# A change to a kernel

A Trainium2 kernel in raw Bass. Each change is traced through the code before it is run; then its result is given, and at the end why.

## The inputs

From the reference program:

~~~python
D_MODEL = 1024
BATCH = 1
SEQ = 4096
DEPTH = 1
CHUNK = 64
D_MIX = D_MODEL
D_SSM = D_MIX // 2
SSM_GROUP = 16
SSM_GROUPS = D_SSM // SSM_GROUP
SSM_STATE = 64
D_ATTN = D_MIX - D_SSM
HEAD_DIM = 64
N_Q_HEADS = D_ATTN // HEAD_DIM
N_KV_HEADS = 2
Q_PER_KV = N_Q_HEADS // N_KV_HEADS
WINDOW = 128
WINDOW_CHUNKS = WINDOW // CHUNK
NUM_BUCKETS = 32
MAX_DISTANCE = 128
RMS_EPS = 1e-6
NEG_INF = -1e30
KV_WIDTH = N_KV_HEADS * HEAD_DIM
SPLITS = (D_SSM, 2 * D_SSM, 2 * D_SSM + D_ATTN, 2 * D_SSM + D_ATTN + KV_WIDTH, 2 * D_SSM + D_ATTN + 2 * KV_WIDTH)
D_IN = 2 * D_SSM + D_ATTN + 2 * KV_WIDTH + D_ATTN
kernel_name = "hymba_s5_swa_sink_hybrid"
_drawn_inputs = setup_inputs
def setup_inputs(seed: int = 0) -> dict:
    key = jax.random.key(seed)
    ks = jax.random.split(key, 18)
    f32 = jnp.float32
    nrm = lambda k, shp, sc: jax.random.normal(k, shp, f32) * sc
    x = jax.random.normal(ks[0], (BATCH, SEQ, D_MODEL), f32)
    norm_g = 1.0 + nrm(ks[1], (DEPTH, D_MODEL), 0.02)
    w_in = nrm(ks[2], (DEPTH, D_MODEL, D_IN), D_MODEL ** -0.5)
    ssm_lambda_re = -0.5 + nrm(ks[3], (DEPTH, SSM_GROUPS, SSM_STATE), 0.01)
    ssm_lambda_im = (jnp.pi * jnp.arange(SSM_STATE, dtype=f32))[None, None, :] + nrm(ks[4], (DEPTH, SSM_GROUPS, SSM_STATE), 0.01)
    ssm_log_dt = jax.random.uniform(ks[5], (DEPTH, SSM_GROUPS), f32, math.log(1e-3), math.log(1e-1))
    ssm_b_re = nrm(ks[6], (DEPTH, SSM_GROUPS, SSM_STATE, SSM_GROUP), (2 * SSM_GROUP) ** -0.5)
    ssm_b_im = nrm(ks[7], (DEPTH, SSM_GROUPS, SSM_STATE, SSM_GROUP), (2 * SSM_GROUP) ** -0.5)
    ssm_c_re = nrm(ks[8], (DEPTH, SSM_GROUPS, SSM_GROUP, SSM_STATE), SSM_STATE ** -0.5)
    ssm_c_im = nrm(ks[9], (DEPTH, SSM_GROUPS, SSM_GROUP, SSM_STATE), SSM_STATE ** -0.5)
    ssm_d = nrm(ks[10], (DEPTH, D_SSM), 1.0)
    ssm_glu_w = nrm(ks[11], (DEPTH, D_SSM, D_SSM), D_SSM ** -0.5)
    ssm_glu_b = nrm(ks[12], (DEPTH, D_SSM), 0.01)
    attn_sinks = nrm(ks[13], (DEPTH, N_Q_HEADS), 0.5)
    rel_bias = nrm(ks[14], (NUM_BUCKETS, N_Q_HEADS), 0.1)
    w_out = nrm(ks[15], (DEPTH, D_MIX, D_MODEL), D_MIX ** -0.5)
    final_norm_g = 1.0 + nrm(ks[16], (D_MODEL,), 0.02)
    return {"x": x, "norm_g": norm_g, "w_in": w_in,
            "ssm_lambda_re": ssm_lambda_re, "ssm_lambda_im": ssm_lambda_im, "ssm_log_dt": ssm_log_dt,
            "ssm_b_re": ssm_b_re, "ssm_b_im": ssm_b_im, "ssm_c_re": ssm_c_re, "ssm_c_im": ssm_c_im,
            "ssm_d": ssm_d, "ssm_glu_w": ssm_glu_w, "ssm_glu_b": ssm_glu_b,
            "attn_sinks": attn_sinks, "rel_bias": rel_bias, "w_out": w_out, "final_norm_g": final_norm_g}
def setup_inputs(seed=0):
    import zlib
    import numpy as np
    out = dict(_drawn_inputs(seed))
    spreads = {}
    factors = {'norm_g': 8.0,
     'ssm_lambda_re': 64.0,
     'ssm_lambda_im': 32.072,
     'ssm_log_dt': 33.352,
     'ssm_b_re': 45.496,
     'ssm_b_im': 45.56,
     'ssm_c_re': 45.312,
     'ssm_c_im': 45.736,
     'ssm_glu_b': 64.0,
     'attn_sinks': 8.0,
     'rel_bias': 8.0,
     'final_norm_g': 8.198}
    for name, (base, spread) in spreads.items():
        noise = np.random.default_rng([zlib.crc32(name.encode()), seed]).standard_normal(out[name].shape)
        drawn = base * np.exp(spread * noise) if base else spread * noise
        out[name] = __import__('jax').numpy.asarray(drawn.astype(out[name].dtype))
    for name, factor in factors.items():
        out[name] = (out[name] * factor).astype(out[name].dtype)
    return out
~~~

## The kernel

This version passes the check below. Parts that the changes do not touch are left out, as marked.

~~~python
import math
from contextlib import ExitStack
import numpy as np
import concourse.bass as bass
from concourse import mybir
F32 = mybir.dt.float32
F16 = mybir.dt.float16
I32 = mybir.dt.int32
ALU = mybir.AluOpType
ACT = mybir.ActivationFunctionType
AX = mybir.AxisListType.X
ABSMAX = bass.bass_isa.ReduceOp.absmax
ds = bass.ds
P = 128
SEQ, D = 4096, 1024
KT = D // P
D_SSM, GROUP, STATE = 512, 16, 64
GROUPS = D_SSM // GROUP
HEADS, HD = 8, 64
CHUNK = 64
BUCKETS, MAX_DISTANCE = 32, 128
EPS = 1e-6
NEG_INF = -1e30
D_IN = 2304
U0, GS0, Q0, K0, V0, GA0 = 0, 512, 1024, 1536, 1664, 1792
STEP = P // GROUP
NCH = SEQ // STEP
LINE = 192
# ... lines 29 to 42 left out
class Chain:
    def __init__(self, eng, sem, base=0):
        self.eng, self.sem, self.base, self.n = eng, sem, base, 0
    def link(self, ins):
        self.n += 1
        ins.then_inc(self.sem, 1)
        self.eng.wait_ge(self.sem, self.base + self.n)
class Layer:
# ... lines 51 to 53 left out
        self.ws = d("ws", [GROUPS, P, 5 * P])
        self.lines = d("lines", [HEADS, CHUNK, LINE])
        self.u_rows = d("u_rows", [SEQ, D_SSM])
        self.q_t = d("q_t", [P, SEQ // CHUNK, 4, CHUNK])
        self.k_t = d("k_t", [P, CHUNK + SEQ])
        self.v_rows = d("v_rows", [CHUNK + SEQ, P])
        self.gs_t = d("gs_t", [4, P, SEQ])
        self.ga_t = d("ga_t", [4, P, SEQ])
        self.y_t = d("y_t", [D_SSM, STEP, NCH])
    def sb(self, ctx, name, shape, dt=F32):
        return ctx.enter_context(self.nc.sbuf_tensor(f"{self.stage}_{name}", shape, dt))
    def ps(self, ctx, name, shape, dt=F32):
        return ctx.enter_context(self.nc.psum_tensor(f"{self.stage}_{name}", shape, dt))
    def sem(self, ctx, *names):
        got = [ctx.enter_context(self.nc.semaphore(f"{self.stage}_{n}")) for n in names]
        return got if len(got) > 1 else got[0]
    def build(self):
        self.stage = "all"
        with ExitStack() as ctx:
            self.ident = self.sb(ctx, "ident", [P, P])
            self.theta_hi = self.sb(ctx, "theta_hi", [P, GROUPS])
            self.theta_lo = self.sb(ctx, "theta_lo", [P, GROUPS])
            self.rho = self.sb(ctx, "rho", [P, GROUPS])
            self.bias_all = self.sb(ctx, "bias_all", [P, 2, 4, P])
# ... lines 78 to 120 stand in the diff
            ct_done, c_ready, pw_ready, g_ready, ca_ready, bb_ready, wt_done, w_copied, w_swapped, k_done, k_copied = \
# ... lines 122 to 131 stand in the diff
                def load(dst, src, sem=loaded):
                    sp.dma_start(dst, src).then_inc(sem, 16)
                    n_loads[0] += 1
                with nc.allow_non_contiguous_dma(reason="small transposed parameters"):
                    for half in (slice(0, H2), slice(H2, P)):
# ... lines 137 to 140 left out
                    load(b0[0:H2], re)
                    load(b0[H2:P], im)
                    load(b0s[0:H2], im)
                    load(b0s[H2:P], re)
                    load(skip[:, :], i["ssm_d"][0].rearrange("(g h) -> h g", h=GROUP))
                    cre, cim = (i[n][0].rearrange("(a g) h p -> (g h) a p", a=4) for n in ("ssm_c_re", "ssm_c_im"))
# ... lines 147 to 152 stand in the diff
                sp.wait_ge(w2_ready, 1)
                sp.dma_start(self.ws[:, :, 4 * P:5 * P].rearrange("g p c -> p g c"),
                             w2[:, :, :, :].rearrange("p g l h -> p g (l h)")).then_inc(stored, 16)
                sp.wait_ge(kpad_ready, 1)
                for j in range(STEP):
# ... lines 158 to 168 stand in the diff
                nc.scalar.activation(s("dt"), s("ldt"), ACT.Exp).then_inc(dt_ready, 1)
                act.wait_ge(arg_ready, 1)
                nc.scalar.activation(s("mag"), s("decay"), ACT.Exp).then_inc(decay_ready, 1)
                act.wait_ge(reduced, 1)
                nc.scalar.activation(s("sin"), s("ang"), ACT.Sin)
# ... lines 174 to 180 stand in the diff
                tt = lambda o, a, b, op: c.link(nc.vector.tensor_tensor(o, a, b, op))
                ts = lambda o, a, x, y, op0, op1: c.link(nc.vector.tensor_scalar(o, a, x, y, op0, op1))
# ... lines 183 to 192 stand in the diff
                tt(s("phi"), s("lim"), s("dt"), M)
                nc.vector.tensor_scalar(s("turns"), s("phi"), 1.0 / TWO_PI, None, M).then_inc(arg_ready, 1)
                v.wait_ge(arg_ready, 1)
                ts(s("whole"), s("turns"), ROUND, ROUND, A, S)
                stt(s("ang"), s("whole"), -C1, s("phi"), M, A)
                stt(s("ang"), s("whole"), -C2, s("ang"), M, A)
                stt(s("ang"), s("whole"), -C3, s("ang"), M, A)
                nc.vector.tensor_scalar(s("ang"), s("ang"), 3.1415925, -3.1415925, ALU.min, ALU.max).then_inc(reduced, 1)
                v.wait_ge(reduced, 1)
# ... lines 202 to 238 left out
                nc.vector.tensor_tensor(pw[:, STEP, 1], s("a"), s("b"), A).then_inc(pw_ready, 1)
# ... lines 240 to 243 left out
                nc.vector.tensor_tensor(bb[:, :, :], bb[:, :, :], tv[:, :, :], A).then_inc(bb_ready, 1)
# ... lines 245 to 248 left out
                for j in range(STEP):
# ... lines 250 to 252 left out
                    if j < STEP - 1:
                        tt(g_in[:, :, j, :], g_in[:, :, j, :], tv[:, :, :], A)
                nc.vector.tensor_tensor(g_in[:, :, j, :], g_in[:, :, j, :], tv[:, :, :], A).then_inc(g_ready, 1)
                for l in range(STEP + 1):
                    tt(ca[:, :, l, :], c1[:, :, :], over_h(pw[:, l, 0]), M)
                    tt(tv[:, :, :], c2[:, :, :], over_h(pw[:, l, 1]), M)
                    if l < STEP:
# ... lines 260 to 281 stand in the diff
                nc.gpsimd.memset(self.ident[:, :], 0.0).then_inc(ident_set, 1)
                g.wait_ge(ident_set, 1)
                nc.gpsimd.affine_select(out=self.ident[:, :], in_=self.ident[:, :], compare_op=ALU.not_equal, fill=1.0,
                                        base=0, pattern=[[-1, P]], channel_multiplier=1).then_inc(ident_ready, 1)
                g.wait_ge(pw_ready, 1)
                for t in range(STEP):
                    c.link(nc.gpsimd.tensor_tensor(w2[:, :, t, :], c2[:, :, :], over_h(pw[:, t + 1, 0]), ALU.mult))
                    c.link(nc.gpsimd.tensor_tensor(tp[:, :, :], c1[:, :, :], over_h(pw[:, t + 1, 1]), ALU.mult))
# ... lines 290 to 295 stand in the diff
                pe.wait_ge(c_loaded, 64)
                for v in range(2):
# ... lines 298 to 303 stand in the diff
                        pe.wait_ge(w_swapped, q - 1)
                    for a in range(4):
# ... lines 306 to 313 stand in the diff
                        g = 4 * q + a
# ... lines 315 to 441 stand in the diff
        ACCS = 3
        seen = {"d": 0, "a": 0}
        nth = []
        for e, _, _ in order:
# ... lines 446 to 448 left out
        with ExitStack() as ctx:
# ... lines 450 to 457 left out
            stage = {e: self.sb(ctx, f"stage_{e}", [P, 2, BLK]) for e in "da"}
# ... lines 459 to 461 left out
            squares, mean_ready, rstd_ready, xs_ready, t_done, hi_ready, lo_ready, acc_done = self.sem(
                ctx, "squares", "mean_ready", "rstd_ready", "xs_ready", "t_done", "hi_ready", "lo_ready", "acc_done")
            moved = {e: self.sem(ctx, f"moved_{e}") for e in "da"}
            stored = {e: [self.sem(ctx, f"stored_{e}{n}") for n in range(2)] for e in "da"}
            x_rows = i["x"][0].rearrange("(t p) d -> t p d", p=P)
            def load_x(sp, T, par):
                sp.wait_ge(xs_ready, T + 1)
                sp.dma_start(x_in[:, par, :], x_rows[ds(T, 1)].rearrange("a p d -> p (a d)")).then_inc(x_loaded[par], 16)
# ... lines 470 to 472 left out
            def dve_mean(v, T, par):
                v.wait_ge(squares, T + 1)
                nc.vector.tensor_scalar(stat[:, par, 1:2], stat[:, par, 0:1], 1.0 / D / X_SCALE ** 2, EPS / X_SCALE ** 2,
                                        ALU.mult, ALU.add).then_inc(mean_ready, 1)
# ... lines 477 to 483 left out
            def pe_transposes(pe, T, par):
                pe.wait_ge(xs_ready, T + 3)
                pe.wait_ge(lo_ready, T + 1)
                for k in range(KT):
                    last = nc.tensor.transpose(t_ps[:, par, k, :], xs[:, par, k * P:(k + 1) * P], self.ident[:, :])
                last.then_inc(t_done, 1)
            def act_hi(act, T, par, t, bp):
                act.wait_ge(t_done, T + 3)
                nc.scalar.copy(x_hi[:, bp, :, t * P:(t + 1) * P], t_ps[:, par]).then_inc(hi_ready, 1)
            def dve_lo(v, T, par, t, bp):
                v.wait_ge(hi_ready, T + 1)
                nc.vector.tensor_tensor(x_lo[:, bp, :, t * P:(t + 1) * P], t_ps[:, par], x_hi[:, bp, :, t * P:(t + 1) * P],
                                        ALU.subtract).then_inc(lo_ready, 1)
# ... lines 497 to 506 left out
            def _(sp):
                sp.sem_inc(q_stored, 16)
                for e in "da":
                    for n in range(2):
                        sp.sem_inc(stored[e][n], 16)
                def body(b, bp, more):
                    pos = b * BLK
                    for n, (e, kind, col) in enumerate(order):
                        if more and n % 4 == 0 and n < 16:
                            load_x(sp, (b + 1) * TILES + n // 4, n // 4 % 2)
                        if kind == "q" and col < Q - 1:
# ... lines 518 to 524 stand in the diff
                            continue
                        if kind == "k":
                            dst = self.k_t[:, ds(pos + CHUNK, BLK)]
                        elif kind == "u":
                            dst = self.u_rows[ds(pos + col * P, P), :]
                        elif kind == "v":
# ... lines 531 to 537 stand in the diff
                for n in range(2):
                    sp.wait_ge(stored["d"][n], 16 + 16 * NB * (ND - Q) // 2)
                    sp.wait_ge(stored["a"][n], 16 + 16 * NB * NA // 2)
            @block.scalar
            def _(act):
# ... lines 543 to 546 left out
                def body(b, bp, more):
                    for n, (e, kind, col) in enumerate(order):
                        if e == "a":
                            act.wait_ge(acc_done, len(order) * b + n + 1)
                            act.wait_ge(stored["a"][nth[n] % 2], 16 * (b * (NA // 2) + nth[n] // 2 + 1))
                            nc.scalar.activation(stage["a"][:, nth[n] % 2, :], acc[:, n % ACCS, :], ACT.Silu,
                                                 scale=self.unscale[:, 0:1]).then_inc(moved["a"], 1)
# ... lines 554 to 562 left out
            def _(v):
                v.sem_inc(moved["d"], ND)
                v.sem_inc(lo_ready, 2)
# ... lines 566 to 568 left out
                def body(b, bp, more):
                    for n, (e, kind, col) in enumerate(order):
                        if e == "d":
# ... lines 572 to 578 left out
                            else:
                                v.wait_ge(stored["d"][nth[n] % 2], 16 * (b * ((ND - Q) // 2) + (nth[n] - Q) // 2 + 1))
                                nc.vector.tensor_scalar(stage["d"][:, nth[n] % 2, :], acc[:, n % ACCS, :],
                                                        self.unscale[:, 0:1], None, ALU.mult).then_inc(moved["d"], 1)
# ... lines 583 to 591 left out
            def _(g):
                g.sem_inc(xs_ready, 2)
                def body(b, bp, more):
                    if more:
                        for t in range(TILES):
                            pool_scale(g, (b + 1) * TILES + t, t % 2)
                blocks(g, lambda T: pool_scale(g, T, T % 2), body)
            @block.tensor
            def _(pe):
                pe.sem_inc(t_done, 2)
                def body(b, bp, more):
                    pe.wait_ge(lo_ready, TILES * (b + 1) + 2)
                    for n, (e, kind, col) in enumerate(order):
                        p = n - ACCS
                        if p >= 0:
                            pe.wait_ge(moved[order[p][0]], per[order[p][0]] * (b + 1) + nth[p] + 1)
                        else:
                            p += len(order)
                            pe.wait_ge(moved[order[p][0]], per[order[p][0]] * b + nth[p] + 1)
                        out = acc[:, n % ACCS, :]
                        parts = ((x_hi, self.w_hi), (x_hi, self.w_lo), (x_lo, self.w_hi))
                        steps = [(k, x, w) for k in range(KT) for x, w in parts]
                        if kind == "v":
# ... lines 615 to 627 stand in the diff
                            pe_transposes(pe, (b + 1) * TILES + n // 4, n // 4 % 2)
                blocks(pe, lambda T: pe_transposes(pe, T, T % 2), body)
    def attention(self):
        nc, i, self.stage = self.nc, self.i, "attention"
        PAIRS = SEQ // P
        with ExitStack() as ctx:
# ... lines 634 to 665 left out
            def _(sp):
                def step(n, slot, at):
                    if has(at, 0):
                        if has(at, 4):
                            sp.wait_ge(scored, n - 3)
                        pos, sem = n * P, qk_loaded[slot]
# ... lines 672 to 675 left out
                    if has(at, 2):
# ... lines 677 to 679 left out
                        pos, sem = (n - 2) * P, vg_loaded[o]
# ... lines 681 to 686 left out
            def _(pe):
                def step(n, slot, at):
                    par = slot % 2
                    if has(at, 0):
# ... lines 691 to 693 left out
                        for kv in range(2):
                            rows = slice(64 * kv, 64 * kv + 64)
                            for e in range(2):
                                for pair in range(2):
                                    c = (2 * e + pair) * P
                                    last = nc.tensor.matmul(s_ps[:, par, kv, c:c + P],
# ... lines 700 to 781 left out
            def _(g):
                def step(n, slot, at):
                    if has(at, 1):
                        before = (slot + 3) % 4
                        g.wait_ge(inv_ready, n)
                        nc.gpsimd.tensor_tensor(s[:, before], s[:, before],
                                                m[:, before, 0, :].unsqueeze(2).to_broadcast([P, 8, P]), ALU.mult).then_inc(normed, 1)
                pipeline(g, step)
    def ssm_scan(self):
        nc, i, self.stage = self.nc, self.i, "ssm_scan"
        BLKS = NCH // P
# ... lines 793 to 796 left out
                rows = self.sb(tctx, "rows", [P, 2, STEP * D_SSM])
# ... lines 798 to 805 left out
                def _(sp):
                    for b in range(BLKS):
                        if b >= 2:
                            sp.wait_ge(grouped_a, b - 1)
                            sp.wait_ge(grouped_d, b - 1)
                        sp.dma_start(rows[:, b % 2, :], src[b]).then_inc(rows_in[b % 2], 16)
                @block.gpsimd
                def _(g):
                    nc.gpsimd.iota(kk[:, :], pattern=[[1, NCH]], base=0, channel_multiplier=0,
                                   allow_small_or_imprecise_dtypes=True).then_inc(counted, 1)
                    g.wait_ge(counted, 1)
# ... lines 817 to 851 left out
                def _(act):
                    mover(act, 0, nc.scalar.copy, moved_a, grouped_a)
                @block.vector
                def _(v):
                    mover(v, 1, nc.vector.tensor_copy, moved_d, grouped_d)
# ... lines 857 to 888 left out
            def _(sp):
                def step(n, slot, at):
                    if has(at, 0):
                        if has(at, 4):
                            sp.wait_ge(y_done, n - 3)
                        sp.dma_start(w[:, slot], self.ws[ds(n, 1)].rearrange("a p (v c) -> p (a v) c", v=5)).then_inc(w_in[slot], 16)
                    if has(at, 3):
                        sp.wait_ge(y_moved, n - 2)
                        o = (slot + 1) % 2
                        for t in range(STEP):
                            sp.dma_start(y_dst[ds(n - 3, 1), t].rearrange("a h k -> h (a k)"),
                                         ys[t * GROUP:(t + 1) * GROUP, o, :]).then_inc(y_out[o], 16)
                pipeline(sp, step)
                for n in range(2):
                    sp.wait_ge(y_out[n], 16 * STEP * GROUPS // 2)
# ... lines 904 to 992 left out
            def _(g):
                for par in range(2):
                    nc.gpsimd.memset(pc[:, par, 0:1], 0.0).then_inc(zeroed, 1)
                    nc.gpsimd.memset(psn[:, par, 0:1], 0.0).then_inc(zeroed, 1)
                g.wait_ge(zeroed, 4)
                def step(n, slot, at):
                    o = (slot + 1) % 2
                    if has(at, 1):
                        g.wait_ge(scanned, n)
                        if has(at, 3):
                            g.wait_ge(y_done, n - 2)
                        nc.gpsimd.tensor_tensor(pc[:, o, 1:], z[:, o, :], cos[:, o, :], ALU.mult)
                        nc.gpsimd.tensor_tensor(psn[:, o, 1:], z[:, o, :], sin[:, o, :], ALU.mult).then_inc(spread, 1)
                pipeline(g, step)
    def out_projection(self):
        nc, i, self.stage = self.nc, self.i, "out_projection"
        BLK = 512
# ... lines 1010 to 1175 left out
            def _(g):
                def step(n, par, at):
                    if has(at, 0):
                        if has(at, 2):
                            g.wait_ge(out_done, 4 * (n - 1))
                        nc.gpsimd.tensor_copy(cat[:, par, 4:8, :], self.y_attn[:, :, ds(n * BLK, BLK)]).then_inc(attn_copied, 1)
                    if has(at, 1):
                        for t in range(4):
                            g.wait_ge(mean_ready, (n - 1) * 4 + t + 1)
                            nc.gpsimd.tensor_tensor(stat[:, t % 2, 2:3], stat[:, t % 2, 1:2], self.minus_half[:, :],
                                                    ALU.pow).then_inc(rstd_ready, 1)
                pipeline(g, step)
_INS = ["x", "norm_g", "w_in", "ssm_lambda_re", "ssm_lambda_im", "ssm_log_dt", "ssm_b_re", "ssm_b_im", "ssm_c_re",
        "ssm_c_im", "ssm_d", "ssm_glu_w", "ssm_glu_b", "attn_sinks", "rel_bias", "w_out", "final_norm_g"]
def kernel(**inputs):
# ... lines 1191 to 1196 left out
    for name, a in given.items():
        arrays[f"in_{name}"] = a
        ins[name] = nc.dram_tensor(f"in_{name}", a.shape, mybir.dt.from_np(a.dtype), kind="ExternalInput").ap()
# ... lines 1200 to 1203 left out
~~~

## The check

Each version is built for the chip and then run in the instruction-level simulator with its race detector on. The run must end, and the outputs must be finite and agree with the reference within bounds. A version can fail by a data race, a semaphore race, a deadlock, NaN or inf, wrong values, a read of memory that it has not written, or a refusal by the build. The simulator fills memory that was never written with NaN and refuses most reads of bytes that still belong to an earlier tile.

## Change 1, to the kernel above

~~~diff
--- before.py
+++ after.py
@@ -78,43 +78,56 @@
             self.bias_first = self.sb(ctx, "bias_first", [P, 2, 4, P])
             self.sink = self.sb(ctx, "sink", [P, 8])
             self.minus_half = self.sb(ctx, "minus_half", [P, 1])
-            self.ssm_parameters()
-            self.bias_tables()
             with ExitStack() as wctx:
-                self.w_hi = self.sb(wctx, "w_hi", [P, KT, D_IN], F16)
-                self.w_lo = self.sb(wctx, "w_lo", [P, KT, D_IN], F16)
+                self.w_parts = self.sb(wctx, "w_parts", [P, KT + 2, D_IN])
+                parts = self.w_parts[:, :, :].bitcast(F16)
+                self.w_hi, self.w_lo = parts[:, :, 0:D_IN], parts[:, :, D_IN:]
                 self.unscale = self.sb(wctx, "unscale", [P, 2])
-                self.split_w_in()
+                self.preparation()
                 self.in_projection()
             self.y_attn = self.sb(ctx, "y_attn", [P, 4, SEQ])
             self.attention()
             self.ssm_scan()
             self.out_projection()
-    def ssm_parameters(self):
-        nc, i, self.stage = self.nc, self.i, "ssm_parameters"
+    def preparation(self):
+        nc, i, self.stage = self.nc, self.i, "preparation"
         with ExitStack() as ctx:
             sb = lambda n, s: self.sb(ctx, n, s)
             H2 = P // 2
-            small = sb("small", [P, 32, GROUPS])
-            row = {}
+            spare = self.w_parts[:, 0:2, :].rearrange("p a m -> p (a m)")
+            wide = [P, GROUPS, GROUP]
+            WIDE = GROUPS * GROUP
+            row, taken = {}, [0]
+            def in_spare(n):
+                taken[0] += n
+                return spare[:, taken[0] - n:taken[0]]
+            small = in_spare(32 * GROUPS).rearrange("p (n g) -> p n g", g=GROUPS)
+            c_nat = in_spare(8 * P).rearrange("p (v a c) -> p v a c", v=2, a=4)
+            b0, b0s, tv, tp = (in_spare(WIDE).rearrange("p (g h) -> p g h", h=GROUP) for _ in range(4))
             def s(name):
                 return small[:, row.setdefault(name, len(row)), :]
             pw = sb("pw", [P, STEP + 1, 2, GROUPS])
-            b0, b0s = sb("b0", [P, GROUPS, GROUP]), sb("b0s", [P, GROUPS, GROUP])
-            bb, bbs = sb("bb", [P, GROUPS, GROUP]), sb("bbs", [P, GROUPS, GROUP])
-            c_nat = sb("c_nat", [P, 2, 4, P])
-            c1, c2 = sb("c1", [P, GROUPS, GROUP]), sb("c2", [P, GROUPS, GROUP])
-            tv, tp = sb("tv", [P, GROUPS, GROUP]), sb("tp", [P, GROUPS, GROUP])
+            bb, bbs = sb("bb", wide), sb("bbs", wide)
+            c1, c2 = sb("c1", wide), sb("c2", wide)
             g_in = sb("g_in", [P, GROUPS, STEP, GROUP])
             ca = sb("ca", [P, GROUPS, STEP + 1, GROUP])
             w2 = sb("w2", [P, GROUPS, STEP, GROUP])
-            w_in = sb("w_in_ssm", [P, GROUPS, 2, P])
+            w_in = sb("w_in_ssm", [P, 2, 4, 2, P])
             kpad = sb("kpad", [GROUP, GROUPS, (2 * STEP - 1) * GROUP])
             skip = sb("skip", [GROUP, GROUPS])
             skip_eye = sb("skip_eye", [GROUP, GROUPS, GROUP])
+            table = sb("table", [BUCKETS, HEADS])
+            hot = sb("hot", [BUCKETS, LINE])
+            line = sb("line", [HEADS, LINE])
+            zeros = sb("zeros", [P, P])
+            gain = sb("gain", [P, KT])
+            most = sb("most", [P, KT])
+            gain_scaled = sb("gain_scaled", [P, KT])
+            top = sb("top", [P, 4])
             ct_ps = self.ps(ctx, "ct_ps", [P, 2, 4, P])
             in_ps = self.ps(ctx, "in_ps", [P, 2, 4, P])
             k_ps = self.ps(ctx, "k_ps", [P, 2, 4, P])
+            line_ps = self.ps(ctx, "line_ps", [P, 512])
             loaded, c_loaded, ident_set, ident_ready, dt_ready, decay_ready, reduced, trig_ready, dve, pool = self.sem(
                 ctx, "loaded", "c_loaded", "ident_set", "ident_ready", "dt_ready", "decay_ready", "reduced",
                 "trig_ready", "dve", "pool")
@@ -122,10 +135,23 @@
                 self.sem(ctx, "ct_done", "c_ready", "pw_ready", "g_ready", "ca_ready", "bb_ready", "wt_done", "w_copied",
                          "w_swapped", "k_done", "k_copied")
             kpad_ready, w2_ready, stored, arg_ready = self.sem(ctx, "kpad_ready", "w2_ready", "stored", "arg_ready")
+            w_stored = [self.sem(ctx, f"w_stored{n}") for n in range(2)]
+            bias_loaded, line_done, line_ready, lines_out, bias_in, bias_ready, zeroed, padded, masked = self.sem(
+                ctx, "bias_loaded", "line_done", "line_ready", "lines_out", "bias_in", "bias_ready", "zeroed", "padded",
+                "masked")
+            g_loaded, most_ready, gained, top_ready, all_ready, scale_ready, hi_ready, lo_ready = self.sem(
+                ctx, "g_loaded", "most_ready", "gained", "top_ready", "all_ready", "scale_ready", "hi_ready", "lo_ready")
+            w_loaded = [self.sem(ctx, f"w_loaded{k}") for k in range(KT)]
+            w_rows = i["w_in"][0].rearrange("(k p) m -> k p m", p=P)
             n_loads = [0]
-            wide = [P, GROUPS, GROUP]
             def over_h(x):
                 return x.unsqueeze(2).to_broadcast(wide)
+            def column_parts():
+                same = lambda a, b: (lambda x: x[:, a:b],) * 2
+                def heads(a, kv):
+                    return (lambda x: x[:, a + kv * 256:a + kv * 256 + 256].rearrange("p (r d) -> p r d", r=4),
+                            lambda x: x[:, a:a + 512].rearrange("p (r v d) -> p v r d", v=2, r=4)[:, kv])
+                return same(U0, Q0), heads(Q0, 0), heads(Q0, 1), same(K0, GA0), heads(GA0, 0), heads(GA0, 1)
             block = ctx.enter_context(nc.Block())
             @block.sync
             def _(sp):
@@ -147,6 +173,36 @@
                     for v, (x, y) in enumerate(((cre, cim), (cim, cre))):
                         sp.dma_start(c_nat[:, v, :, 0:H2], x).then_inc(c_loaded, 16)
                         sp.dma_start(c_nat[:, v, :, H2:P], y).then_inc(c_loaded, 16)
+                    sp.dma_start(gain[:, :], i["norm_g"][0].rearrange("(k p) -> p k", p=P)).then_inc(g_loaded, 16)
+                sp.dma_start(table[:, :], i["rel_bias"]).then_inc(bias_loaded, 16)
+                sp.dma_start(hot[:, :], i["one_hot"]).then_inc(bias_loaded, 16)
+                for k in range(KT):
+                    sp.dma_start(self.w_parts[:, k + 2, :], w_rows[k]).then_inc(w_loaded[k], 16)
+                sink = i["attn_sinks"][0].rearrange("(k p r) -> r k p", k=2, p=2)
+                with nc.allow_non_contiguous_dma(reason="sinks, one by one"):
+                    for r in range(2):
+                        for e in range(2):
+                            for k in range(2):
+                                sp.dma_start(self.sink[64 * r:64 * r + 64, 4 * k + 2 * e:4 * k + 2 * e + 2],
+                                             sink[r, k].partition_broadcast(64)).then_inc(padded, 16)
+                sp.wait_ge(zeroed, 1)
+                sp.dma_start(self.k_t[:, 0:CHUNK], zeros[:, 0:CHUNK]).then_inc(padded, 16)
+                sp.dma_start(self.v_rows[0:CHUNK, :], zeros[0:CHUNK, :]).then_inc(padded, 16)
+                sp.wait_ge(line_ready, 1)
+                sp.dma_start(self.lines, line[:, :].unsqueeze(1).to_broadcast([HEADS, CHUNK, LINE])).then_inc(lines_out, 16)
+                sp.wait_ge(lines_out, 16)
+                for kv in range(2):
+                    for r in range(2):
+                        rows = slice(64 * r, 64 * r + 64)
+                        for e, c0, key, n in ((1, 0, 0, P), (0, 0, 64, 64), (0, 64, 0, 64)):
+                            src = bass.AP(self.lines.tensor, self.lines.offset + (kv * 4 + r) * CHUNK * LINE + 63 + key,
+                                          [[LINE - 1, 64], [2 * CHUNK * LINE, 2], [1, n]])
+                            sp.dma_start(self.bias_all[rows, kv, 2 * e:2 * e + 2, c0:c0 + n], src).then_inc(bias_in, 16)
+                for q in range(GROUPS // 4):
+                    sp.wait_ge(w_copied, q + 1)
+                    sp.wait_ge(w_swapped, q + 1)
+                    sp.dma_start(self.ws[4 * q:4 * q + 4, :, 0:2 * P].rearrange("g p c -> p g c"),
+                                 w_in[:, q % 2].rearrange("p g v c -> p g (v c)")).then_inc(w_stored[q % 2], 16)
                 sp.wait_ge(ca_ready, 1)
                 sp.dma_start(self.ws[:, :, 3 * P:4 * P].rearrange("g p c -> p g c"),
                              ca[:, :, 1:, :].rearrange("p g l h -> p g (l h)")).then_inc(stored, 16)
@@ -158,11 +214,10 @@
                     lo = (STEP - 1 - j) * GROUP
                     sp.dma_start(self.ws[:, j * GROUP:(j + 1) * GROUP, 2 * P:3 * P].rearrange("g h c -> h g c"),
                                  kpad[:, :, lo:lo + P]).then_inc(stored, 16)
-                sp.wait_ge(w_copied, GROUPS // 4)
-                sp.wait_ge(w_swapped, GROUPS // 4)
-                sp.dma_start(self.ws[:, :, 0:2 * P].rearrange("g p c -> p g c"),
-                             w_in[:, :, :, :].rearrange("p g v c -> p g (v c)")).then_inc(stored, 16)
-                sp.wait_ge(stored, 16 * (STEP + 3))
+                sp.wait_ge(stored, 16 * (STEP + 2))
+                for n in range(2):
+                    sp.wait_ge(w_stored[n], 16 * GROUPS // 8)
+                sp.wait_ge(padded, 16 * (8 + 2))
             @block.scalar
             def _(act):
                 act.wait_ge(loaded, 16 * n_loads[0])
@@ -174,7 +229,18 @@
                 nc.scalar.activation(s("sin_half"), s("ang"), ACT.Sin, scale=0.5).then_inc(trig_ready, 1)
                 for q in range(GROUPS // 4):
                     act.wait_ge(wt_done, q + 1)
-                    nc.scalar.copy(w_in[:, 4 * q:4 * q + 4, 0, :], in_ps[:, q % 2]).then_inc(w_copied, 1)
+                    if q >= 2:
+                        act.wait_ge(w_stored[q % 2], 16 * (q // 2))
+                    nc.scalar.copy(w_in[:, q % 2, :, 0, :], in_ps[:, q % 2]).then_inc(w_copied, 1)
+                act.wait_ge(w2_ready, 1)
+                act.wait_ge(scale_ready, 1)
+                for k in range(KT):
+                    if k >= 2:
+                        act.wait_ge(lo_ready, k - 1)
+                    for frm, to in column_parts():
+                        last = nc.scalar.activation(to(self.w_hi[:, k, :]), frm(self.w_parts[:, k + 2, :]), ACT.Identity,
+                                                    scale=gain_scaled[:, k:k + 1])
+                    last.then_inc(hi_ready, 1)
             @block.vector
             def _(v):
                 c = Chain(v, dve)
@@ -183,10 +249,15 @@
                 stt = lambda o, a, x, b, op0, op1: c.link(nc.vector.scalar_tensor_tensor(
                     out=o, in0=a, scalar=x, in1=b, op0=op0, op1=op1))
                 M, A, S = ALU.mult, ALU.add, ALU.subtract
+                nc.vector.memset(self.minus_half[:, :], -0.5)
+                nc.vector.memset(zeros[:, :], 0.0).then_inc(zeroed, 1)
+                c.link(nc.vector.memset(kpad[:, :, 0:(STEP - 1) * GROUP], 0.0))
                 v.wait_ge(ct_done, 1)
                 for half, sign in ((slice(0, H2), 1.0), (slice(H2, P), -1.0)):
                     ts(c1[half].rearrange("p (a g) h -> p a (g h)", a=4), ct_ps[half, 0], sign, None, M, ALU.bypass)
                 ts(c2[:, :, :].rearrange("p (a g) h -> p a (g h)", a=4), ct_ps[:, 1], -1.0, None, M, ALU.bypass)
+                v.wait_ge(line_done, 1)
+                nc.vector.tensor_copy(line[:, :], line_ps[0:HEADS, 0:LINE]).then_inc(line_ready, 1)
                 v.wait_ge(loaded, 16 * n_loads[0])
                 v.wait_ge(dt_ready, 1)
                 tt(s("decay"), s("lre"), s("dt"), M)
@@ -260,22 +331,51 @@
                         tt(ca[:, :, l, :], ca[:, :, l, :], tv[:, :, :], A)
                 nc.vector.tensor_tensor(ca[:, :, l, :], ca[:, :, l, :], tv[:, :, :], A).then_inc(ca_ready, 1)
                 for q in range(GROUPS // 4):
+                    v.wait_ge(w_loaded[q], 16)
+                    nc.vector.tensor_reduce(most[:, q:q + 1], self.w_parts[:, q + 2, :], AX, ALU.max,
+                                            apply_absolute_value=True).then_inc(most_ready, 1)
                     v.wait_ge(wt_done, q + 1)
                     v.wait_ge(w_copied, q + 1)
-                    nc.vector.tensor_copy(w_in[:, 4 * q:4 * q + 4, 1, 0:H2], in_ps[:, q % 2, :, H2:P])
-                    nc.vector.tensor_scalar(w_in[:, 4 * q:4 * q + 4, 1, H2:P], in_ps[:, q % 2, :, 0:H2], -1.0, None,
+                    nc.vector.tensor_copy(w_in[:, q % 2, :, 1, 0:H2], in_ps[:, q % 2, :, H2:P])
+                    nc.vector.tensor_scalar(w_in[:, q % 2, :, 1, H2:P], in_ps[:, q % 2, :, 0:H2], -1.0, None,
                                             M).then_inc(w_swapped, 1)
-                c.link(nc.vector.memset(kpad[:, :, 0:(STEP - 1) * GROUP], 0.0))
+                    v.wait_ge(k_done, q + 1)
+                    nc.vector.tensor_copy(kpad[:, 4 * q:4 * q + 4, (STEP - 1) * GROUP:],
+                                          k_ps[0:GROUP, q % 2]).then_inc(k_copied, 1)
+                v.wait_ge(g_loaded, 16)
+                v.wait_ge(most_ready, KT)
+                nc.vector.tensor_tensor(most[:, :], most[:, :], gain[:, :], M).then_inc(gained, 1)
+                v.wait_ge(gained, 1)
+                nc.vector.tensor_reduce(top[:, 0:1], most[:, :], AX, ALU.max, apply_absolute_value=True).then_inc(top_ready, 1)
                 v.wait_ge(ident_ready, 1)
                 tt(skip_eye[:, :, :], self.ident[0:GROUP, 0:GROUP].unsqueeze(1).to_broadcast([GROUP, GROUPS, GROUP]),
                    skip[:, :].unsqueeze(2).to_broadcast([GROUP, GROUPS, GROUP]), M)
-                for q in range(GROUPS // 4):
-                    v.wait_ge(k_done, q + 1)
-                    nc.vector.tensor_copy(kpad[:, 4 * q:4 * q + 4, (STEP - 1) * GROUP:],
-                                          k_ps[0:GROUP, q % 2]).then_inc(k_copied, 1)
                 v.wait_ge(k_copied, GROUPS // 4)
                 tap0 = kpad[:, :, (STEP - 1) * GROUP:STEP * GROUP]
                 nc.vector.tensor_tensor(tap0, tap0, skip_eye[:, :, :], A).then_inc(kpad_ready, 1)
+                v.wait_ge(all_ready, 1)
+                ts(top[:, 2:3].bitcast(I32), top[:, 1:2].bitcast(I32), 0x7F800000, None, ALU.bitwise_and, ALU.bypass)
+                ts(top[:, 2:3], top[:, 2:3], 2.0 ** -100, None, ALU.max, ALU.bypass)
+                c.link(nc.vector.reciprocal(top[:, 3:4], top[:, 2:3]))
+                ts(top[:, 3:4], top[:, 3:4], 2.0 ** 14, None, M, ALU.bypass)
+                nc.vector.tensor_scalar(gain_scaled[:, :], gain[:, :], top[:, 3:4], None, M).then_inc(scale_ready, 1)
+                ts(self.unscale[:, 0:1], top[:, 2:3], 2.0 ** -19, None, M, ALU.bypass)
+                ts(self.unscale[:, 1:2], top[:, 2:3], 2.0 ** -22, None, M, ALU.bypass)
+                v.wait_ge(bias_in, 16 * 12)
+                nc.vector.tensor_copy(self.bias_first[:, :, :, :], self.bias_all[:, :, :, :]).then_inc(bias_ready, 1)
+                v.wait_ge(bias_ready, 1)
+                nc.vector.memset(self.bias_first[:, :, 0:2, 64:128], NEG_INF).then_inc(masked, 1)
+                v.wait_ge(masked, 1)
+                for k in range(KT):
+                    v.wait_ge(hi_ready, k + 1)
+                    if k >= 2:
+                        v.wait_ge(lo_ready, k - 1)
+                    for frm, to in column_parts():
+                        last = nc.vector.scalar_tensor_tensor(out=to(self.w_lo[:, k, :]), in0=frm(self.w_parts[:, k + 2, :]),
+                                                              scalar=gain_scaled[:, k:k + 1], in1=to(self.w_hi[:, k, :]),
+                                                              op0=M, op1=S)
+                    last.then_inc(lo_ready, 1)
+                v.wait_ge(lo_ready, KT)
             @block.gpsimd
             def _(g):
                 c = Chain(g, pool)
@@ -290,6 +390,8 @@
                     if t < STEP - 1:
                         c.link(nc.gpsimd.tensor_tensor(w2[:, :, t, :], w2[:, :, t, :], tp[:, :, :], ALU.subtract))
                 nc.gpsimd.tensor_tensor(w2[:, :, t, :], w2[:, :, t, :], tp[:, :, :], ALU.subtract).then_inc(w2_ready, 1)
+                g.wait_ge(top_ready, 1)
+                nc.gpsimd.partition_all_reduce(top[:, 1:2], top[:, 0:1], P, ABSMAX).then_inc(all_ready, 1)
             @block.tensor
             def _(pe):
                 pe.wait_ge(ident_ready, 1)
@@ -298,6 +400,8 @@
                     for a in range(4):
                         last = nc.tensor.transpose(ct_ps[:, v, a, :], c_nat[:, v, a, :], self.ident[:, :])
                 last.then_inc(ct_done, 1)
+                pe.wait_ge(bias_loaded, 32)
+                nc.tensor.matmul(line_ps[0:HEADS, 0:LINE], table[:, :], hot[:, :], start=True, stop=True).then_inc(line_done, 1)
                 pe.wait_ge(g_ready, 1)
                 for q in range(GROUPS // 4):
                     if q >= 2:
@@ -306,8 +410,8 @@
                         last = nc.tensor.transpose(in_ps[:, q % 2, a, :],
                                                    g_in[:, 4 * q + a].rearrange("p j h -> p (j h)"), self.ident[:, :])
                     last.then_inc(wt_done, 1)
-                pe.wait_ge(ca_ready, 1)
-                for q in range(GROUPS // 4):
+                    if q == 0:
+                        pe.wait_ge(ca_ready, 1)
                     if q >= 2:
                         pe.wait_ge(k_copied, q - 1)
                     for a in range(4):
@@ -315,127 +419,15 @@
                         last = nc.tensor.matmul(k_ps[0:GROUP, q % 2, a, :], bb[:, g, :],
                                                 ca[:, g, 0:STEP, :].rearrange("p l h -> p (l h)"), start=True, stop=True)
                     last.then_inc(k_done, 1)
-    def bias_tables(self):
-        nc, i, self.stage = self.nc, self.i, "bias_tables"
-        with ExitStack() as ctx:
-            table = self.sb(ctx, "table", [BUCKETS, HEADS])
-            hot = self.sb(ctx, "hot", [BUCKETS, LINE])
-            line = self.sb(ctx, "line", [HEADS, LINE])
-            zeros = self.sb(ctx, "zeros", [P, P])
-            line_ps = self.ps(ctx, "line_ps", [P, 512])
-            loaded, line_done, line_ready, lines_out, bias_in, bias_ready, zeroed, padded, masked = self.sem(
-                ctx, "loaded", "line_done", "line_ready", "lines_out", "bias_in", "bias_ready", "zeroed", "padded", "masked")
-            block = ctx.enter_context(nc.Block())
-            count = [0]
-            @block.sync
-            def _(sp):
-                sp.dma_start(table[:, :], i["rel_bias"]).then_inc(loaded, 16)
-                sp.dma_start(hot[:, :], i["one_hot"]).then_inc(loaded, 16)
-                sink = i["attn_sinks"][0].rearrange("(k p r) -> r k p", k=2, p=2)
-                with nc.allow_non_contiguous_dma(reason="sinks, one by one"):
-                    for r in range(2):
-                        for e in range(2):
-                            for k in range(2):
-                                sp.dma_start(self.sink[64 * r:64 * r + 64, 4 * k + 2 * e:4 * k + 2 * e + 2],
-                                             sink[r, k].partition_broadcast(64)).then_inc(padded, 16)
-                                count[0] += 16
-                sp.wait_ge(zeroed, 1)
-                sp.dma_start(self.k_t[:, 0:CHUNK], zeros[:, 0:CHUNK]).then_inc(padded, 16)
-                sp.dma_start(self.v_rows[0:CHUNK, :], zeros[0:CHUNK, :]).then_inc(padded, 16)
-                sp.wait_ge(line_ready, 1)
-                sp.dma_start(self.lines, line[:, :].unsqueeze(1).to_broadcast([HEADS, CHUNK, LINE])).then_inc(lines_out, 16)
-                sp.wait_ge(lines_out, 16)
-                for head in range(HEADS):
-                    kv, pair, r = head // 4, head // 2 % 2, head % 2
-                    rows = slice(64 * r, 64 * r + 64)
-                    for e, c0, key in ((1, 0, 0), (1, 64, 64), (0, 0, 64), (0, 64, 0)):
-                        src = bass.AP(self.lines.tensor, self.lines.offset + head * CHUNK * LINE + 63 + key,
-                                      [[LINE - 1, 64], [1, 64]])
-                        sp.dma_start(self.bias_all[rows, kv, 2 * e + pair, c0:c0 + 64], src).then_inc(bias_in, 16)
-                sp.wait_ge(padded, count[0] + 32)
-            @block.tensor
-            def _(pe):
-                pe.wait_ge(loaded, 32)
-                nc.tensor.matmul(line_ps[0:HEADS, 0:LINE], table[:, :], hot[:, :], start=True, stop=True).then_inc(line_done, 1)
-            @block.vector
-            def _(v):
-                nc.vector.memset(self.minus_half[:, :], -0.5)
-                nc.vector.memset(zeros[:, :], 0.0).then_inc(zeroed, 1)
-                v.wait_ge(line_done, 1)
-                nc.vector.tensor_copy(line[:, :], line_ps[0:HEADS, 0:LINE]).then_inc(line_ready, 1)
-                v.wait_ge(bias_in, 16 * 4 * HEADS)
-                nc.vector.tensor_copy(self.bias_first[:, :, :, :], self.bias_all[:, :, :, :]).then_inc(bias_ready, 1)
-                v.wait_ge(bias_ready, 1)
-                nc.vector.memset(self.bias_first[:, :, 0:2, 64:128], NEG_INF).then_inc(masked, 1)
-                v.wait_ge(masked, 1)
-    def split_w_in(self):
-        nc, i, self.stage = self.nc, self.i, "split_w_in"
-        with ExitStack() as ctx:
-            raw = self.sb(ctx, "w_raw", [P, KT, D_IN])
-            gain = self.sb(ctx, "gain", [P, KT])
-            most = self.sb(ctx, "most", [P, KT])
-            top = self.sb(ctx, "top", [P, 4])
-            g_in, gained, reduced, top_ready, all_ready, dve, scale_ready, hi_ready, lo_ready = self.sem(
-                ctx, "g_in", "gained", "reduced", "top_ready", "all_ready", "dve", "scale_ready", "hi_ready", "lo_ready")
-            w_in_sem = [self.sem(ctx, f"w_loaded{k}") for k in range(KT)]
-            w = i["w_in"][0].rearrange("(k p) m -> p k m", p=P)
-            plain = ((4 * P, K0, P), (5 * P, GS0, 4 * P), (13 * P, U0, 4 * P), (17 * P, V0, P))
-            block = ctx.enter_context(nc.Block())
-            @block.sync
-            def _(sp):
-                with nc.allow_non_contiguous_dma(reason="one column of gains"):
-                    sp.dma_start(gain[:, :], i["norm_g"][0].rearrange("(k p) -> p k", p=P)).then_inc(g_in, 16)
-                for k in range(KT):
-                    for to, frm, n in plain:
-                        sp.dma_start(raw[:, k, to:to + n], w[:, k, frm:frm + n]).then_inc(w_in_sem[k], 16)
-                    for to, frm in ((0, Q0), (9 * P, GA0)):
-                        for kv in range(2):
-                            dst = raw[:, k, to:to + 4 * P].rearrange("p (r v d) -> p v r d", r=4, v=2)
-                            sp.dma_start(dst[:, kv], w[:, k, frm + kv * 256:frm + kv * 256 + 256].rearrange(
-                                "p (r d) -> p r d", r=4)).then_inc(w_in_sem[k], 16)
-            @block.vector
-            def _(v):
-                c = Chain(v, dve)
-                v.wait_ge(g_in, 16)
-                for k in range(KT):
-                    v.wait_ge(w_in_sem[k], 8 * 16)
-                    nc.vector.tensor_scalar(raw[:, k, :], raw[:, k, :], gain[:, k:k + 1], None, ALU.mult).then_inc(gained, 1)
-                    v.wait_ge(gained, k + 1)
-                    nc.vector.tensor_reduce(most[:, k:k + 1], raw[:, k, :], AX, ALU.max,
-                                            apply_absolute_value=True).then_inc(reduced, 1)
-                v.wait_ge(reduced, KT)
-                nc.vector.tensor_reduce(top[:, 0:1], most[:, :], AX, ALU.max).then_inc(top_ready, 1)
-                v.wait_ge(all_ready, 1)
-                c.link(nc.vector.tensor_scalar(top[:, 2:3].bitcast(I32), top[:, 1:2].bitcast(I32), 0x7F800000, None,
-                                               ALU.bitwise_and))
-                c.link(nc.vector.tensor_scalar(top[:, 2:3], top[:, 2:3], 2.0 ** -100, None, ALU.max))
-                c.link(nc.vector.reciprocal(top[:, 3:4], top[:, 2:3]))
-                c.link(nc.vector.tensor_scalar(self.unscale[:, 0:1], top[:, 2:3], 2.0 ** -19, None, ALU.mult))
-                c.link(nc.vector.tensor_scalar(self.unscale[:, 1:2], top[:, 2:3], 2.0 ** -22, None, ALU.mult))
-                nc.vector.tensor_scalar(top[:, 3:4], top[:, 3:4], 2.0 ** 14, None, ALU.mult).then_inc(scale_ready, 1)
-                v.wait_ge(scale_ready, 1)
-                for k in range(KT):
-                    v.wait_ge(hi_ready, k + 1)
-                    nc.vector.scalar_tensor_tensor(out=self.w_lo[:, k, :], in0=raw[:, k, :], scalar=top[:, 3:4],
-                                                   in1=self.w_hi[:, k, :], op0=ALU.mult, op1=ALU.subtract).then_inc(lo_ready, 1)
-                v.wait_ge(lo_ready, KT)
-            @block.gpsimd
-            def _(g):
-                g.wait_ge(top_ready, 1)
-                nc.gpsimd.partition_all_reduce(top[:, 1:2], top[:, 0:1], P, ABSMAX).then_inc(all_ready, 1)
-            @block.scalar
-            def _(act):
-                act.wait_ge(scale_ready, 1)
-                for k in range(KT):
-                    nc.scalar.activation(self.w_hi[:, k, :], raw[:, k, :], ACT.Identity, scale=top[:, 3:4]).then_inc(hi_ready, 1)
     def in_projection(self):
         nc, i, self.stage = self.nc, self.i, "in_projection"
         BLK, TILES = 512, 4
         NB = SEQ // BLK
         X_SCALE = 32.0
-        order = [("d", "q", 0), ("a", "gs", 5), ("d", "q", 1), ("a", "gs", 6), ("d", "q", 2), ("a", "gs", 7),
-                 ("d", "q", 3), ("a", "gs", 8), ("d", "k", 4), ("a", "ga", 9), ("d", "u", 0), ("a", "ga", 10),
-                 ("d", "u", 1), ("a", "ga", 11), ("d", "u", 2), ("a", "ga", 12), ("d", "u", 3), ("d", "v", 0)]
+        order = [("d", "q", 0), ("a", "gs", 0), ("d", "q", 1), ("a", "gs", 1), ("d", "q", 2), ("a", "gs", 2),
+                 ("d", "q", 3), ("a", "gs", 3), ("d", "k", 0), ("a", "ga", 0), ("d", "u", 0), ("a", "ga", 1),
+                 ("d", "u", 1), ("a", "ga", 2), ("d", "u", 2), ("a", "ga", 3), ("d", "u", 3), ("d", "v", 0)]
+        first_column = {"gs": GS0, "q": Q0, "k": K0, "ga": GA0}
         Q = 4
         ND = sum(e == "d" for e, _, _ in order)
         NA = len(order) - ND
@@ -518,7 +510,6 @@
                             continue
                         sp.wait_ge(moved[e], per[e] * (b + 1) + nth[n] + 1)
                         src = stage[e][:, nth[n] % 2, :]
-                        r = {"gs": col - 5, "ga": col - 9}.get(kind)
                         if kind == "q":
                             sp.dma_start(self.q_t[:, ds(b * (BLK // CHUNK), BLK // CHUNK)],
                                          q_stage[:, :, :, :]).then_inc(q_stored, 16)
@@ -531,7 +522,7 @@
                             dst = self.v_rows[ds(pos + CHUNK, BLK), :].rearrange("(t p) d -> p t d", p=P)
                             src = src.rearrange("p (t d) -> p t d", t=TILES)
                         else:
-                            dst = {"gs": self.gs_t, "ga": self.ga_t}[kind][r, :, ds(pos, BLK)]
+                            dst = {"gs": self.gs_t, "ga": self.ga_t}[kind][col, :, ds(pos, BLK)]
                         sp.dma_start(dst, src).then_inc(stored[e][nth[n] % 2], 16)
                 blocks(sp, lambda T: load_x(sp, T, T % 2), body)
                 sp.wait_ge(q_stored, 16 + 16 * NB)
@@ -615,13 +606,14 @@
                             for t in range(TILES):
                                 for m, (k, x, w) in enumerate(steps):
                                     last = nc.tensor.matmul(out[:, t * P:(t + 1) * P], x[:, bp, k, t * P:(t + 1) * P],
-                                                            w[:, k, 17 * P:18 * P], start=m == 0, stop=m == len(steps) - 1)
+                                                            w[:, k, V0:V0 + P], start=m == 0, stop=m == len(steps) - 1)
                         else:
                             for m, (k, x, w) in enumerate(steps):
                                 if kind == "u":
-                                    lhs, rhs = x[:, bp, k, col * P:(col + 1) * P], w[:, k, 13 * P:17 * P]
+                                    lhs, rhs = x[:, bp, k, col * P:(col + 1) * P], w[:, k, U0:U0 + 512]
                                 else:
-                                    lhs, rhs = w[:, k, col * P:(col + 1) * P], x[:, bp, k, :]
+                                    c0 = first_column[kind] + col * P
+                                    lhs, rhs = w[:, k, c0:c0 + P], x[:, bp, k, :]
                                 last = nc.tensor.matmul(out, lhs, rhs, start=m == 0, stop=m == len(steps) - 1)
                         last.then_inc(acc_done, 1)
                         if more and n % 4 == 3 and n < 16:
~~~

### Trace

1. Inventory.
- Allocation: `w_parts` [128, 10, 2304] F32 replaces `w_hi`/`w_lo`. Three stages become `preparation`. `small`, `c_nat`, `b0`, `b0s`, `tv`, `tp` move to `spare` (slots 0 and 1). `w_in` shrinks to two slots. The bias and gain buffers and `line_ps` join.
- Semaphores: `w_stored[2]`, `w_loaded[8]`, and the bias and split ones. `column_parts` is added.
- Sync: gain, table, hot, weights, sinks, pads, 12 bias DMAs, eight `ws` DMAs, new final waits.
- Scalar: `w_stored` waits, then the hi loop. Vector: early memsets, `line` copy, merged q loop, scale, bias, lo loop. GpSimd: all-reduce. Tensor: line matmul, merged q loop.
- `in_projection`: natural column offsets.

2. Does `spare` fit? `small` takes 32*32 = 1024 floats, `c_nat` 8*128 = 1024, and four wide arrays of 512 take 2048. The sum is 4096 of 2*2304 = 4608, so nothing reaches slot 2, where raw tile 0 lands.

3. SBUF, in bytes per partition. Persistent: 512 + 3*128 + 4096 + 4096 + 32 + 4 = 9124. Weights and unscale: 92160 + 8. Stage: pw 2304, four wide 8192, g_in 16384, ca 18432, w2 16384, w_in 8192, kpad 30720, skip and eye 2176, table/hot/line/zeros 2080, gain group and top 112. These sum to 104976. The total is 206268 against about 208 KiB, the usable size the Trainium skill gives under "SBUF size: 192, 224, or 256?". Over 6 KiB remain, enough for small padding. PSUM uses 2+2+2+1 = 7 banks of 8. `in_projection` carries 18432 bytes more than before, but its own buffers are far smaller than the dropped raw copy plus slack.

4. Can hi tile 0 overwrite live spare data? `w_hi[:, k]` and `w_lo[:, k]` fill bytes 0..4607 and 4608..9215 of slot k. Spare users:
- Tensor reads `c_nat`, then `ct_done`, which Vector waits for.
- Vector reads `small`, `b0`, `tv`, last in the op that increments `ca_ready`, before its later `scale_ready`.
- Scalar's reads end at `trig_ready`.
- GpSimd reads `tp` last in the op that increments `w2_ready`.

The loads were awaited by `loaded` and `c_loaded`. Scalar executes `act.wait_ge(w2_ready, 1)` and `act.wait_ge(scale_ready, 1)` before hi 0. Vector is strict FIFO, and its increment follows all its spare work. Both sides are covered.

5. The sliding overlay. Raw k is in slot k+2.
- k=0: hi writes slot 0, reads slot 2. Lo waits `hi_ready` 1.
- k=2: hi writes slot 2, which holds raw 0. `act.wait_ge(lo_ready, k - 1)` needs 1, meaning lo 0 has finished reading raw 0; lo 0 itself followed hi 0.
- k=7: hi needs `lo_ready` 6, so lo 5 is done, and slot 7 held raw 5. Lo 7 waits `hi_ready` 8 and `lo_ready` 6.

Within one k, destination slot and source slot differ by two, and `in1` is the other half of the destination slot. Could the two loops lock? Hi 2 needs lo 0, which needs hi 0 only. No cycle arises. Six instructions share one increment on the last; the Trainium skill says Scalar and Vector queues are strict FIFO.

6. Are the raw tiles landed? Vector waits `w_loaded[q]` for q = 0..7, each with one DMA, before `scale_ready`. Scalar inherits that.

7. Columns. `same(U0, Q0)` covers 0..1023; heads at 1024 with kv 0 and 1 cover 1024..1535; `same(K0, GA0)` covers 1536..1791; GA heads cover 1792..2303. For a head block, source a+kv*256+r*64+d goes to a+r*128+kv*64+d, which is the removed DMA's permutation. No destination column is left unwritten. The source and destination are [128, 4, 64] alike.

8. Projection reads: q at Q0+col*128, gs at GS0+col*128 with cols 0..3 (formerly 5..8 at raw 640 = 5P), k at K0, ga at GA0, u at `U0:U0 + 512`, v at `V0:V0 + P`. The store index is now `col`, equal to the former col-5 and col-9. The Vector q-stage lines are left out; q cols are unchanged.

9. Scaling. `most` holds max |raw| per partition and k; multiplied by gain, then reduced with absolute value, it gives max |raw*gain| within rounding. For exponent 2^e, gain_scaled = gain*2^14/2^e, so products stay below about 2^15, finite in fp16. Scalar and Vector both form raw*gain_scaled, so lo is the residual. The `unscale` constants match the old ones. The steps from `top[:, 1:2]` are chained, with `all_ready` before them and `gained`/`most_ready` before the reduce. `ts` with `bypass` and None is the form used on `c1`; for the bitwise op it adds no arithmetic stage.

10. `w_in` double buffer. q=0,1 have no wait. q=2: Scalar waits `w_stored[0]` 16, the q=0 DMA. q=7: `w_stored[1]` 48, the DMAs of q = 1, 3, 5. The DMA of q+2 is issued only after `w_copied` q+3, which follows that wait, so no two DMAs in flight share a semaphore. Vector writes the second half after `w_copied` q+1 and inherits the release. The final waits are 16*32//8 = 64, four DMAs each.

11. Merged q loops. Tensor q=0: transpose after `g_ready`, then `ca_ready`, then k matmuls. Vector signals `ca_ready` before its loop, so `wt_done` 1, `w_copied` 1, `k_done` 1 all come. q=2: Tensor needs `w_swapped` 1 and `k_copied` 1, both from Vector's trip 0. Trip 7 needs 6 and 6. Every `in_ps` half and `k_ps` half is one 2 KiB bank. Scalar reads a bank, then Vector after `w_copied`, then Tensor after `w_swapped`, so accesses do not meet.

12. Does Sync block anything? It waits `zeroed` (Vector's start), `line_ready`, `lines_out`, then per q on `w_copied`/`w_swapped`. `line_ready` needs `line_done`, which needs `bias_loaded` 32, issued before. The weights are issued before these waits too. The bias DMAs are issued before the q stores, and Vector's `bias_in` wait comes last. The GpSimd `top_ready` wait comes after w2, which needs only `pw_ready`. The queue advances in every case.

13. Counts. `stored`: ca, w2, eight kpad = STEP+2. `padded`: 8 sinks + 2 = 10. `bias_in`: 2*2*3 = 12. Each is awaited only at its total. The early kpad memset touches columns 0..111; the k copies start at 112.

14. Bias pattern. Head = 4kv+2pair+r; base (4kv+r) plus pair step 2*CHUNK*LINE agrees. For e=1, n=128 joins (c0 0, key 0) and (64, 64). The index in a line copy is 63-p+c, at most 190 < 192, at least 0. `lines_out` 16 precedes the reads.

15. A correction of emphasis to step 4: the `unscale` writes come after `scale_ready`, but they read `top`, not spare, and `c.link` completes them inside the block. The F16 `bitcast` of a contiguous last dimension gives 4608 elements; its support in the builder is not visible, and is the remaining doubt.

16. Weighing. No fault followed. The riskiest access is hi/lo over live spare and raw data, closed by `act.wait_ge(w2_ready, 1)`, `act.wait_ge(scale_ready, 1)` and `act.wait_ge(lo_ready, k - 1)`. The forecast is a pass, with a builder refusal or tight space as the lesser risk.

Verdict before the run: it passes the check (chance of passing: 87 in 100).

### Result

The version passed the check.

## Why change 1 passed

A near version deadlocked:

~~~text
DeadlockException: Deadlock detected!
simulate(): machine quiescent with 43 timeline(s) still parked — deadlock:
  core 0 I-108: parked on SemWait { wait: SyncWait { sync_type: semaphore, id: 118, ant_name: Some("preparation_w_swapped"), wait_mode: sem_ge_imm, wait_value: Some(2), wait_reg: None }, receive_overhead_ns: 0 }
  core 0 I-161: parked on SemWait { wait: SyncWait { sync_type: semaphore, id: 116, ant_name: Some("preparation_wt_done"), wait_mode: sem_ge_imm, wait_value: Some(4), wait_reg: None }, receive_overhead_ns: 4 }
[cut]
~~~

From that version to this one:

~~~diff
--- before.py
+++ after.py
@@ -411,6 +411,6 @@
                                                    g_in[:, 4 * q + a].rearrange("p j h -> p (j h)"), self.ident[:, :])
                     last.then_inc(wt_done, 1)
-                pe.wait_ge(ca_ready, 1)
-                for q in range(GROUPS // 4):
+                    if q == 0:
+                        pe.wait_ge(ca_ready, 1)
                     if q >= 2:
                         pe.wait_ge(k_copied, q - 1)
~~~

The place where this could most easily have broken is the interleaving of the two Tensor loops. Vector's trip q now signals `w_swapped`, then executes `v.wait_ge(k_done, q + 1)`. So Tensor must produce k matmul q before the transposes run far ahead.

The passing version does this: trip q issues four transposes and then four k matmuls, with `pe.wait_ge(ca_ready, 1)` under `if q == 0:`. Vector signals `ca_ready` before its loop, so trip 0 can finish. Tensor's later waits, on `w_swapped` and `k_copied` at q - 1, are met by Vector's trip q - 2.

In the near version all transposes came first. Vector's trip 0 raised `w_swapped` to 1 and then needed `k_done` 1. Tensor passed q=2 on `w_swapped` 1, but q=3 needed 2; I-108, parked on `w_swapped` with value 2, is Sync's trip 1. `wt_done` stood at 3, so I-161, waiting for 4, is Scalar's trip 3: Vector has not left its trip 0. Vector's parked `k_done` wait is likely in the cut text.

The rule comes from the code and the message: two in-order engines may not each wait for something the other issues after its own parked wait. The cycle is in the semaphores themselves, so the near version would likely hang a chip too (not run).

The trace in hindsight. Step 11 decided it: it walks Tensor's trip 0 through `k_done` 1 and trip 2 through `w_swapped` 1 and `k_copied` 1, exactly the order the near version lacks.

Step 12 is false in "Vector's `bias_in` wait comes last": waits on `bias_ready`, `masked`, `hi_ready` and `lo_ready` follow it. The progress conclusion still holds.

Step 3 rested on left-out lines for the size of the `in_projection` buffers. Its printed sums recount correctly: 9124, 104976 and 206268. The pass settles that allocation fits and that the builder accepts the `bitcast` view doubted in step 15. It settles nothing about the chip.

To carry over. When two loops on one engine feed another engine's loops and the consumer's loops are merged, merge the producer's in the same order, and run the waits by hand through the first trip that needs a reused buffer (here q=2 and q=3).
